# Hybrid transformer block: gated convolution, causal attention, gated feed-forward, residuals

A Trainium2 kernel in Tile, and a series of changes to it. Each change is traced through the code, then its result is given.

The kernel walks a list of weight slots, four per chunk of 1024 rows, and each slot holds two 128-row blocks of 512 columns. Weights are loaded into five `raw` buffers, split into a rounded high part and a remainder by ScalarE and VectorE or GpSimd, and multiplied by `mm3` as three TensorE products per block into PSUM tiles of tag `mm` (four banks). The lists `pre`, `jobs`, `post` and `late` place the remaining work at fixed points of later slots: normalisation, gates, depthwise convolution refills, attention heads and transposes through the two banks of tag `tr`. Tile's slot waits and semaphores order producers against consumers, while `tc.manual_schedule()` leaves the order of issue to the code.

## The inputs

The reference program's inputs, by name, type and shape:

~~~text
x: float32 [1, 256, 1024]
norm1_g: float32 [1, 1024]
w_in: float32 [1, 1024, 7168]
dw_w: float32 [1, 31, 1024]
dw_b: float32 [1, 1024]
conv_ln_g: float32 [1, 1024]
conv_ln_b: float32 [1, 1024]
w_conv_out: float32 [1, 1024, 1024]
q_norm_g: float32 [1, 128]
k_norm_g: float32 [1, 128]
w_attn_out: float32 [1, 1024, 1024]
w_out: float32 [1, 1024, 1024]
norm2_g: float32 [1, 1024]
w_ffn_gate: float32 [1, 1024, 2816]
w_ffn_up: float32 [1, 1024, 2816]
w_ffn_down: float32 [1, 2816, 1024]
~~~

## The kernel

This version passes the check below.

~~~python
from collections import defaultdict
from contextlib import ExitStack
import concourse.bass as bass
import concourse.tile as tile
from concourse import mybir
from concourse.masks import make_identity
from concourse._compat import with_exitstack
F32 = mybir.dt.float32
F32R = mybir.dt.float32r
BF16 = mybir.dt.bfloat16
AF = mybir.ActivationFunctionType
ALU = mybir.AluOpType
PSUM = bass.MemoryType.PSUM
P = 128
D = 1024
S = 256
T = S // P
H = 8
KC = 31
FF = 2816
KD = D // P
KF = FF // P
CW = 512
G = 2
EPS = 1e-6
BIG = 1e30
N_DW = KD * KC
C_DB, C_LG, C_LB, C_G2 = (KD * i for i in range(4))
C_QG = 4 * KD
C_KG = C_QG + 1
C_DW = C_KG + 1
N_PAR = C_DW + N_DW
RAW_BUFS = 5
POOL_FROM, POOL_TO = 12, 60
POOL_EVERY = 2
SPL_BUFS = 8
AHEAD = 6
HEAD_STEP = (0, 3, 6, 9)
HEAD_TURN = ((1, 2, 3, 4), (1, 2, 4, 5))
SLOT = 2.6
LOW_PART = 1.14
TAP = 0.4
TAP_ALONE = 0.53
LAG = 1.0
REFILL = 2
LEAD = 12
WARM = 10
XG = 16
TABLE_SLOT = 57
class Chunk:
    def __init__(self, name, w, lhs, nk, done):
        self.name, self.w, self.lhs, self.nk, self.done = name, w, lhs, nk, done
        self.acc = None
@with_exitstack
def hybrid_block(ctx: ExitStack, tc: tile.TileContext, x, xT, par, w_in, w_co, w_ao, w_o, w_gu, w_dn, out):
    nc = tc.nc
    cst = ctx.enter_context(tc.tile_pool(name="cst", bufs=1))
    wp = ctx.enter_context(tc.tile_pool(name="wp", bufs=1))
    t8 = ctx.enter_context(tc.tile_pool(name="t8", bufs=2))
    sm = ctx.enter_context(tc.tile_pool(name="sm", bufs=2))
    ps = ctx.enter_context(tc.tile_pool(name="ps", bufs=1, space=PSUM))
    early = ctx.enter_context(ExitStack())
    ea = early.enter_context(tc.tile_pool(name="ea", bufs=1))
    ctx.enter_context(tc.manual_schedule())
    def bank(name, *shape):
        return ps.tile([P, *shape], F32, tag="tr", bufs=2, name=name)
    slots = []
    pre, jobs, post, late = (defaultdict(list) for _ in range(4))
    busy = defaultdict(int)
    pe_side, dve_side = defaultdict(float), defaultdict(float)
    def add(*chunks):
        n = chunks[0].nk // G
        parts = [range(n)] if len(chunks) == 1 else [range(n // 2), range(n // 2, n)]
        for part in parts:
            for c in chunks:
                slots.extend((c, g) for g in part)
    raw, hi, lo = {}, {}, {}
    at = {"dma": 0, "split": 0}
    def parts(i):
        return [slice(j, j + 1) for j in range(G)] if i < 3 else [slice(0, G)]
    def stream_dma(upto):
        while at["dma"] < min(upto, len(slots)):
            i = at["dma"]
            c, g = slots[i]
            raw[i] = wp.tile([P, G, CW], F32, tag="raw", bufs=RAW_BUFS, name=f"raw{i}")
            for part in parts(i):
                if i == 0:
                    load_x(part.start, part.stop)
                (nc.sync if i or part.start else nc.scalar).dma_start(raw[i][:, part, :], c.w[g][:, part, :])
                between(i, part)
            at["dma"] += 1
    def on_pool(i):
        return POOL_FROM <= i < POOL_TO and i % POOL_EVERY == POOL_EVERY - 1
    def stream_split(upto):
        while at["split"] < min(upto, len(slots)):
            i = at["split"]
            hi[i] = wp.tile([P, G, CW], F32R, tag="whi", bufs=SPL_BUFS, name=f"whi{i}")
            lo[i] = wp.tile([P, G, CW], F32R, tag="wlo", bufs=SPL_BUFS, name=f"wlo{i}")
            r = raw.pop(i)
            eng = nc.gpsimd if on_pool(i) else nc.vector
            for part in parts(i):
                if i == 0:
                    split_x(part.start)
                nc.scalar.copy(hi[i][:, part, :], r[:, part, :])
                eng.tensor_sub(lo[i][:, part, :], r[:, part, :], hi[i][:, part, :].bitcast(F32))
            at["split"] += 1
    def pair(name):
        return (
            t8.tile([P, KD, S], F32R, tag="t8h", name=name + "h"),
            t8.tile([P, KD, S], F32R, tag="t8l", name=name + "l"),
        )
    def mm3(c, i, g, t, acc=None, cols=slice(0, CW), first=0, last=None):
        xh, xl = c.lhs()
        acc = c.acc[t] if acc is None else acc
        last = c.nk - 1 if last is None else last
        tok = slice(t * P, (t + 1) * P)
        for j in range(G):
            k = g * G + j
            nc.tensor.matmul(acc, xh[:, k, tok], hi[i][:, j, cols], start=(k == first), stop=False)
            nc.tensor.matmul(acc, xl[:, k, tok], hi[i][:, j, cols], start=False, stop=False)
            nc.tensor.matmul(acc, xh[:, k, tok], lo[i][:, j, cols], start=False, stop=(k == last))
    prm = cst.tile([P, N_PAR], F32, name="prm")
    xt = ea.tile([P, XG + KD * S], F32, tag="vs", name="xt")
    xs = cst.tile([P, T, D], F32, name="xs")
    warm = cst.tile([P, P], BF16, name="warm")
    nc.vector.memset(warm, 0.0)
    tiny = cst.tile([P, 1], F32, name="tiny")
    def load_table(func):
        nc.scalar.activation(tiny, warm[:, :1], func)
    wps = bank("wps", 4, P)
    for _ in range(WARM):
        nc.tensor.matmul(wps, warm, warm[:, None, :].to_broadcast([P, 4, P]), start=True, stop=True)
    ident = cst.tile([P, P], F32, name="ident")
    make_identity(nc, ident)
    ones = cst.tile([P, 1], F32, name="ones")
    nc.gpsimd.memset(ones, 1.0)
    mhalf = cst.tile([P, 8], F32, name="mhalf")
    nc.gpsimd.memset(mhalf, -0.5)
    mone = cst.tile([P, T], F32, name="mone")
    nc.gpsimd.memset(mone, -1.0)
    dist = cst.tile([P, 3, P], F32, name="dist")
    for b, base in ((0, 0), (1, -P), (2, 0)):
        nc.gpsimd.iota(dist[:, b, :], pattern=[[1, P]], base=base, channel_multiplier=-1,
                       allow_small_or_imprecise_dtypes=True)
    for b in (0, 2):
        nc.gpsimd.affine_select(out=dist[:, b, :], in_=dist[:, b, :], compare_op=ALU.is_ge, fill=-BIG,
                                base=0, pattern=[[-1, P]], channel_multiplier=1)
    def rsqrt_mean(o, ss, n, width):
        nc.gpsimd.tensor_scalar(o, ss, 1.0 / n, EPS, op0=ALU.mult, op1=ALU.add)
        nc.gpsimd.tensor_tensor(o, o, mhalf[:, :width], op=ALU.pow)
    xg, aoT, yT, mT, hT = {}, {}, {}, {}, {}
    rstd = cst.tile([P, T], F32, name="rstd")
    rhalf = cst.tile([P, T], F32, name="rhalf")
    rstd2 = cst.tile([P, T], F32, name="rstd2")
    gqs = cst.tile([P, 1], F32, name="gqs")
    def r1(t):
        return rstd[:, t : t + 1]
    cacc, ca = {}, {}
    yt = {}
    bst = sm.tile([P, T, 4, 6], F32, bufs=1, name="bst")
    mv = sm.tile([P, T, 2], F32, bufs=1, name="mv")
    lr = sm.tile([P, T], F32, bufs=1, name="lr")
    chains = [{"j": None, "k": 0, "next": b} for b in range(2)]
    load = {"pe": 0.0, "dve": 0.0, "turn": 0}
    def clear(ch):
        j = ch["next"]
        cv = ch["cv"] = ps.tile([P, KC - 1 + S], F32, tag=f"cv{j % 2}", bufs=1, name=f"cv{j}")
        nc.vector.memset(cv[:, : KC - 1], 0.0)
    def refill(ch):
        j, cv = ch["next"], ch["cv"]
        for t in range(T):
            nc.tensor.transpose(cv[:, KC - 1 + t * P : KC - 1 + (t + 1) * P],
                                ca[j // 2][:, t, (j % 2) * P : (j % 2 + 1) * P], ident)
        cacc[j] = ea.tile([P, S], F32, tag="cacc", bufs=4, name=f"cacc{j}")
        ch["j"], ch["k"], ch["next"] = j, 0, j + 2
    def conv_tap(ch):
        j, k = ch["j"], ch["k"]
        w = prm[:, C_DW + j * KC + k : C_DW + j * KC + k + 1]
        src = ch["cv"][:, k : k + S]
        if k == 0:
            nc.vector.tensor_scalar(cacc[j], src, w, prm[:, C_DB + j : C_DB + j + 1], op0=ALU.mult, op1=ALU.add)
        else:
            nc.vector.scalar_tensor_tensor(cacc[j], src, w, cacc[j], op0=ALU.mult, op1=ALU.add)
        ch["k"] += 1
    def run_taps(slot, until):
        while load["dve"] + TAP <= until:
            live = [ch for ch in chains if ch["j"] is not None]
            if not live:
                return
            load["turn"] += 1
            ch = live[load["turn"] % len(live)]
            if len(live) > 1 and load["turn"] % 3 == 0:
                a, b = chains
                lead = (a["j"] - b["j"] + 1) // 2 * KC + a["k"] - b["k"]
                aim = 0 if a["j"] == KD - 2 else LEAD
                ch = a if lead < aim else b if lead > aim else ch
            conv_tap(ch)
            load["dve"] += TAP if len(live) > 1 else TAP_ALONE
            if ch["k"] == KC:
                j, ch["j"] = ch["j"], None
                want_refill(slot, ch)
                if j % 2:
                    last = j == KD - 1
                    at_ = slot + 3
                    if not last and not busy[slot + REFILL]:
                        at_ = slot + REFILL
                    while not last and busy[at_] > 1:
                        at_ += 1
                    (post if at_ == slot + REFILL else jobs)[at_].append(lambda p=j // 2: norm_stats(p))
                    busy[at_] += at_ != slot + REFILL
                    pe_side[at_] += 0.45
                    dve_side[at_] += 0.7
                    if last:
                        for i in range(4):
                            jobs[at_ + 2 + i // 2].append(lambda i=i: norm_back(2 * i))
    def want_refill(slot, ch):
        j = ch["next"]
        if j < KD and j // 2 in ca:
            clear(ch)
            slot += REFILL
            (jobs if busy[slot] else post)[slot].append(lambda: refill(ch))
            pe_side[slot] += 0.25
            dve_side[slot] += 0.1
    def conv_done(p):
        def done(slot, acc):
            first = slot + (2 if p == 0 else 1)
            def gate():
                a = ea.tile([P, T, 256], F32, tag="ca", bufs=4, name=f"ca{p}")
                for t in range(T):
                    sg = sm.tile([P, 256], F32, tag="e0", name=f"csg{p}{t}")
                    nc.scalar.activation(sg, acc[t][:, :256], AF.Sigmoid, scale=r1(t))
                    nc.vector.scalar_tensor_tensor(a[:, t, :], acc[t][:, 256:], r1(t), sg, op0=ALU.mult, op1=ALU.mult)
                ca[p] = a
                for ch in chains:
                    if ch["j"] is None and ch["next"] // 2 == p:
                        clear(ch)
                        (jobs[first + 2] if p == 0 else post[first]).append(lambda ch=ch: refill(ch))
            pre[first].append(gate)
            dve_side[first] += 0.8
        return done
    def norm_stats(p):
        if not yt:
            yt[0] = ea.tile([P, T, D], F32, tag="yt", name="yt")
        tr = bank(f"ytr{p}", T, 256)
        for t in range(T):
            for j in range(2):
                nc.tensor.transpose(tr[:, t, j * P : (j + 1) * P], cacc[2 * p + j][:, t * P : (t + 1) * P], ident)
        nc.scalar.copy(yt[0][:, :, p * 256 : (p + 1) * 256], tr)
        for t in range(T):
            nc.vector.bn_stats(bst[:, t, p, :], tr[:, t, :])
        if p == KD // 2 - 1:
            norm_scale()
    def norm_scale():
        for t in range(T):
            nc.vector.bn_aggr(mv[:, t, :], bst[:, t])
        rsqrt_mean(lr, mv[:, :, 1], 1, T)
        for t in range(T):
            nc.vector.tensor_scalar(yt[0][:, t, :], yt[0][:, t, :], mv[:, t, 0:1], lr[:, t : t + 1],
                                    op0=ALU.subtract, op1=ALU.mult)
    def norm_back(k2):
        if not yT:
            yT[0] = pair("y")
        yh, yl = yT[0]
        tr = bank(f"yb{k2}", 2, S)
        sl = sm.tile([P, 2, S], F32, tag="u", name=f"sl{k2}")
        for j in range(2):
            for t in range(T):
                nc.tensor.transpose(tr[:, j, t * P : (t + 1) * P],
                                    yt[0][:, t, (k2 + j) * P : (k2 + j + 1) * P], ident)
        for j in range(2):
            k = k2 + j
            nc.scalar.activation(sl[:, j, :], tr[:, j, :], AF.Silu, bias=prm[:, C_LB + k : C_LB + k + 1],
                                 scale=prm[:, C_LG + k : C_LG + k + 1])
        nc.scalar.copy(yh[:, k2 : k2 + 2, :], sl)
        nc.vector.tensor_sub(yl[:, k2 : k2 + 2, :], sl, yh[:, k2 : k2 + 2, :].bitcast(F32))
    vs = {}
    qk = {}
    def normed(name, b):
        def done(slot, acc):
            st = {}
            def squares(t):
                if t == 0:
                    st["sq"] = sm.tile([P, T, 4], F32, tag="sq", name="sq")
                sq = st["sq"]
                for h in range(4):
                    junk = sm.tile([P, P], F32, tag="junk", name="junk")
                    nc.scalar.activation(junk, acc[t][:, h * P : (h + 1) * P], AF.Square, scale=r1(t),
                                         accum_out=sq[:, t, h : h + 1])
            def root():
                m = st["m"] = sm.tile([P, T, 4], F32, tag="m", name="m")
                rsqrt_mean(m.rearrange("p t h -> p (t h)"), st["sq"].rearrange("p t h -> p (t h)"), P, 8)
                for t in range(T):
                    nc.gpsimd.tensor_scalar_mul(m[:, t, :], m[:, t, :], r1(t))
            def scale(t):
                if t == 0:
                    qk[name, b] = ea.tile([P, T, CW], F32, tag=name, name=f"{name}{b}")
                o = qk[name, b]
                for h in range(4):
                    nc.scalar.activation(o[:, t, h * P : (h + 1) * P], acc[t][:, h * P : (h + 1) * P], AF.Copy,
                                         scale=st["m"][:, t, h : h + 1])
            late[slot + 1].append(lambda: squares(0))
            late[slot + 2].append(lambda: squares(1))
            late[slot + 2].append(root)
            late[slot + 3].append(lambda: scale(0))
            pre[slot + 4].append(lambda: scale(1))
        return done
    def v_done(b):
        def done(slot, acc):
            def evac(t):
                if not vs:
                    vs[0] = ea.tile([P, T, D], F32, tag="vs", name="vs")
                nc.scalar.activation(vs[0][:, t, b * CW : (b + 1) * CW], acc[t], AF.Copy, scale=r1(t))
            late[slot + 1].append(lambda: evac(0))
            late[slot + 2].append(lambda: evac(1))
            at_ = [slot + 2 + i for i in HEAD_STEP]
            for i in range(4):
                head(slot + HEAD_TURN[b][i], at_[i], at_[i + 1] + 4 if i < 3 else at_[i] + 5, 4 * b + i)
        return done
    def head(first, slot, end, h):
        hs = slice((h % 4) * P, (h % 4 + 1) * P)
        vh = slice(h * P, (h + 1) * P)
        halves = ((0, slice(0, 1)), (1, slice(1, 3)))
        s = {}
        def turn():
            tq = bank(f"tq{h}", 4, P)
            for i, n in enumerate("qk"):
                for t in range(T):
                    nc.tensor.transpose(tq[:, 2 * i + t, :], qk[n, h // 4][:, t, hs], ident)
            s["q"] = sm.tile([P, S], F32, tag="qT", bufs=4, name=f"qT{h}")
            s["k"] = sm.tile([P, S], F32, tag="kT", bufs=4, name=f"kT{h}")
            nc.scalar.activation(s["q"], tq[:, 0:2, :], AF.Copy, scale=gqs)
            nc.scalar.activation(s["k"], tq[:, 2:4, :], AF.Copy, scale=prm[:, C_KG : C_KG + 1])
        def score():
            s["bias"] = sm.tile([P, 3, P], F32, tag="bias", name=f"bias{h}")
            nc.gpsimd.tensor_scalar_mul(s["bias"], dist, 2.0 ** (-8.0 * (h + 1) / H))
            s["sc"] = bank(f"sc{h}", 4, P)
            nc.tensor.matmul(s["sc"][:, 1:3, :], s["q"][:, P:], s["k"], start=True, stop=True)
            nc.tensor.matmul(s["sc"][:, 0, :], s["q"][:, :P], s["k"][:, :P], start=True, stop=True)
            most()
        def most():
            s["nmx"] = sm.tile([P, T], F32, tag="nmx", name=f"nmx{h}")
            for t, b in halves:
                nc.vector.tensor_tensor_reduce(s["bias"][:, b, :], s["sc"][:, b, :], s["bias"][:, b, :], scale=-1.0,
                                               scalar=3.0e38, op0=ALU.add, op1=ALU.min,
                                               accum_out=s["nmx"][:, t : t + 1])
        def expo():
            p = s["p"] = sm.tile([P, 3, P], F32, tag="p", name=f"p{h}")
            den = s["den"] = sm.tile([P, T], F32, tag="den", name=f"den{h}")
            for t, b in halves:
                nc.scalar.activation(p[:, b, :], s["bias"][:, b, :], AF.Exp, bias=s["nmx"][:, t : t + 1], scale=-1.0,
                                     accum_out=den[:, t : t + 1])
            nc.gpsimd.tensor_tensor(den, den, mone, op=ALU.pow)
        def divide():
            for t, b in halves:
                nc.scalar.activation(s["p"][:, b, :], s["p"][:, b, :], AF.Copy, scale=s["den"][:, t : t + 1])
        def turn_p():
            tp = bank(f"tp{h}", 4, P)
            for i in range(3):
                nc.tensor.transpose(tp[:, i, :], s["p"][:, i, :], ident)
            s["pT"] = sm.tile([P, 3, P], F32, tag="pT", name=f"pT{h}")
            nc.scalar.copy(s["pT"], tp[:, 0:3, :])
        def values():
            if not aoT:
                aoT[0] = pair("ao")
            pv = bank(f"pv{h}", S)
            nc.tensor.matmul(pv, vs[0][:, 0, vh], s["pT"][:, 0:2, :], start=True, stop=False)
            nc.tensor.matmul(pv[:, P:], vs[0][:, 1, vh], s["pT"][:, 2, :], start=False, stop=True)
            nc.scalar.copy(aoT[0][0][:, h, :], pv)
            nc.vector.tensor_sub(aoT[0][1][:, h, :], pv, aoT[0][0][:, h, :].bitcast(F32))
        for i in (first, slot, slot + 4, end):
            busy[i] += 1
        pe_side[first] += 0.45
        pe_side[slot] += 0.65
        pe_side[slot + 4] += 0.35
        pe_side[end] += 0.65
        dve_side[slot] += 0.7
        dve_side[end] += 0.35
        jobs[slot].insert(0, score)
        jobs[first].append(turn)
        pre[slot + 2].append(expo)
        pre[slot + 3].append(divide)
        jobs[slot + 4].append(turn_p)
        jobs[end].append(values)
    sgs = ea.tile([P, 2, T, D], F32, tag="sgs", name="sgs")
    mg = sgs[:, 1]
    def gate_done(i, b):
        def done(slot, acc):
            def evac():
                for t in range(T):
                    nc.scalar.activation(sgs[:, i, t, b * CW : (b + 1) * CW], acc[t], AF.Tanh,
                                         scale=rhalf[:, t : t + 1])
            pre[slot + 1].append(evac)
        return done
    def attn_done(b):
        cols = slice(b * CW, (b + 1) * CW)
        def done(slot, acc):
            def evac():
                for t in range(T):
                    nc.vector.scalar_tensor_tensor(mg[:, t, cols], mg[:, t, cols], 1.0, acc[t],
                                                   op0=ALU.add, op1=ALU.mult)
            late[slot + 1].append(evac)
        return done
    def merge_done(b):
        cols = slice(b * CW, (b + 1) * CW)
        def done(slot, acc):
            def evac():
                for t in range(T):
                    u = sm.tile([P, CW], F32, tag="u", name=f"u{b}{t}")
                    nc.vector.scalar_tensor_tensor(u, sgs[:, 0, t, cols], 1.0, acc[t], op0=ALU.add, op1=ALU.mult)
                    nc.vector.tensor_add(mg[:, t, cols], mg[:, t, cols], u)
            def turn():
                if not mT:
                    mT[0] = pair("m")
                mh, ml = mT[0]
                for k2 in (4 * b, 4 * b + 2):
                    tr = bank(f"mtr{k2}", 2, S)
                    for j in range(2):
                        for t in range(T):
                            nc.tensor.transpose(tr[:, j, t * P : (t + 1) * P],
                                                mg[:, t, (k2 + j) * P : (k2 + j + 1) * P], ident)
                    nc.scalar.activation(mh[:, k2 : k2 + 2, :], tr, AF.Copy, scale=0.5)
                    nc.vector.scalar_tensor_tensor(ml[:, k2 : k2 + 2, :], tr, 0.5, mh[:, k2 : k2 + 2, :].bitcast(F32),
                                                   op0=ALU.mult, op1=ALU.subtract)
            pre[slot + 1].append(evac)
            jobs[slot + 2].append(turn)
        return done
    s2 = sm.tile([P, 128], F32, bufs=1, name="s2")[:, : 2 * T].rearrange("p (t b) -> p t b", b=2)
    def out_done(b):
        cols = slice(b * CW, (b + 1) * CW)
        def done(slot, acc):
            def evac():
                for t in range(T):
                    nc.vector.tensor_add(xs[:, t, cols], xs[:, t, cols], acc[t])
            def turn():
                if not hT:
                    hT[0] = pair("h")
                hh, hl = hT[0]
                for k2 in (4 * b, 4 * b + 2):
                    tr = bank(f"htr{k2}", 2, S)
                    for j in range(2):
                        for t in range(T):
                            nc.tensor.transpose(tr[:, j, t * P : (t + 1) * P],
                                                xs[:, t, (k2 + j) * P : (k2 + j + 1) * P], ident)
                    for j in range(2):
                        k = k2 + j
                        g = prm[:, C_G2 + k : C_G2 + k + 1]
                        nc.scalar.activation(hh[:, k, :], tr[:, j, :], AF.Copy, scale=g)
                        nc.vector.scalar_tensor_tensor(hl[:, k, :], tr[:, j, :], g, hh[:, k, :].bitcast(F32),
                                                       op0=ALU.mult, op1=ALU.subtract)
            def squares():
                for t in range(T):
                    junk = sm.tile([P, CW], F32, tag="u", name="junk2")
                    nc.scalar.activation(junk, xs[:, t, cols], AF.Square, accum_out=s2[:, t, b : b + 1])
                if b:
                    nc.vector.tensor_add(rstd2, s2[:, :, 0], s2[:, :, 1])
                    rsqrt_mean(rstd2, rstd2, D, T)
            pre[slot + 1].append(evac)
            jobs[slot + 2].append(turn)
            late[slot + 2].append(squares)
        return done
    ff = {}
    def ffn_done(c):
        def done(slot, acc):
            f = {}
            def gate():
                for t in range(T):
                    r = rstd2[:, t : t + 1]
                    sg = sm.tile([P, 256], F32, tag="e0", name=f"fs{c}{t}")
                    nc.scalar.activation(sg, acc[t][:, :256], AF.Silu, scale=r)
                    f[t] = sm.tile([P, 256], F32, tag="e1", name=f"f{c}{t}")
                    nc.vector.scalar_tensor_tensor(f[t], acc[t][:, 256:], r, sg, op0=ALU.mult, op1=ALU.mult)
            def turn():
                if not ff:
                    early.close()
                    late_pool = ctx.enter_context(tc.tile_pool(name="ff", bufs=1))
                    ff[0] = (late_pool.tile([P, KF, S], F32R, name="fh"), late_pool.tile([P, KF, S], F32R, name="fl"))
                fh, fl = ff[0]
                k2 = slice(2 * c, 2 * c + 2)
                tr = bank(f"ftr{c}", 2, S)
                for j in range(2):
                    for t in range(T):
                        nc.tensor.transpose(tr[:, j, t * P : (t + 1) * P], f[t][:, j * P : (j + 1) * P], ident)
                nc.scalar.copy(fh[:, k2, :], tr)
                nc.vector.tensor_sub(fl[:, k2, :], tr, fh[:, k2, :].bitcast(F32))
            pre[slot + 1].append(gate)
            jobs[slot + 2].append(turn)
        return done
    def store(b, t, acc, cols=slice(0, CW)):
        to = slice(b * CW + cols.start, b * CW + cols.stop)
        o = sm.tile([P, cols.stop - cols.start], F32, tag="u", name=f"o{b}{t}{cols.start}")
        nc.vector.tensor_add(o, acc, xs[:, t, to])
        nc.sync.dma_start(out[t * P : (t + 1) * P, to], o)
    def down_done(b):
        def done(slot, acc):
            if b == 0:
                late[slot + 1].append(lambda: [store(b, t, acc[t]) for t in range(T)])
        return done
    for p in range(KD // 2):
        add(Chunk(f"conv{p}", w_in[p], lambda: xg[0], KD, conv_done(p)))
    for b in range(2):
        add(Chunk(f"q{b}", w_in[4 + b], lambda: xg[0], KD, normed("q", b)))
        add(Chunk(f"k{b}", w_in[6 + b], lambda: xg[0], KD, normed("k", b)))
        add(Chunk(f"v{b}", w_in[8 + b], lambda: xg[0], KD, v_done(b)))
    for i in range(2):
        for b in range(2):
            add(Chunk(f"g{i}{b}", w_in[10 + 2 * i + b], lambda: xg[0], KD, gate_done(i, b)))
    for b in range(2):
        add(Chunk(f"ao{b}", w_ao[b], lambda: aoT[0], KD, attn_done(b)))
    add(*(Chunk(f"co{b}", w_co[b], lambda: yT[0], KD, merge_done(b)) for b in range(2)))
    add(*(Chunk(f"wo{b}", w_o[b], lambda: mT[0], KD, out_done(b)) for b in range(2)))
    ffn = [Chunk(f"gu{c}", w_gu[c], lambda: hT[0], KD, ffn_done(c)) for c in range(FF // 256)]
    add(*ffn[:2])
    for c in ffn[2:]:
        add(c)
    for b in range(2):
        add(Chunk(f"dn{b}", w_dn[b], lambda: ff[0], KF, down_done(b)))
    xg[0] = pair("xg")
    def xk(k0, k1):
        return xt[:, XG + k0 * S : XG + k1 * S].rearrange("p (k s) -> p k s", s=S)
    def load_x(k0, k1):
        cols = slice(XG + k0 * S if k0 else 0, XG + k1 * S)
        nc.sync.dma_start(xt[:, cols], xT[:, cols])
    def between(i, part):
        if i == 0:
            if part.stop == G:
                load_x(2, 4)
        elif i < KD // 2 - 1 and part.stop == G:
            load_x(2 * i + 2, 2 * i + 4)
    def split_x(k):
        g, one = xt[:, k : k + 1], slice(k, k + 1)
        nc.scalar.activation(xg[0][0][:, one, :], xk(k, k + 1), AF.Copy, scale=g)
        nc.vector.scalar_tensor_tensor(xg[0][1][:, one, :], xk(k, k + 1), g, xg[0][0][:, one, :].bitcast(F32),
                                       op0=ALU.mult, op1=ALU.subtract)
    stream_dma(AHEAD)
    load_table(AF.Sigmoid)
    sq = ea.tile([P, 2, S], F32, tag="yt", name="sq0")
    def square(q):
        if q == 0:
            nc.scalar.activation(sq, xk(0, 2), AF.Square)
            return
        s = sm.tile([P, 2, S], F32, tag="u", name=f"xsq{q}")
        nc.scalar.activation(s, xk(2 * q, 2 * q + 2), AF.Square)
        nc.gpsimd.tensor_add(sq, sq, s)
        if q == KD // 2 - 1:
            nc.gpsimd.tensor_add(sq[:, 0, :], sq[:, 0, :], sq[:, 1, :])
    for i in range(6):
        stream_split(i + 1)
        for k in (2 * i + 2, 2 * i + 3):
            if k < KD:
                split_x(k)
        if i >= 2:
            square(i - 2)
    def first_norm():
        ss = bank("ss", T)
        for t in range(T):
            nc.tensor.matmul(ss[:, t : t + 1], sq[:, 0, t * P : (t + 1) * P], ones, start=True, stop=True)
        nc.vector.tensor_scalar(rstd, ss, 1.0 / D, EPS, op0=ALU.mult, op1=ALU.add)
        nc.gpsimd.tensor_tensor(rstd, rstd, mhalf[:, :T], op=ALU.pow)
        nc.gpsimd.tensor_scalar_mul(rhalf, rstd, 0.5)
        nc.gpsimd.tensor_scalar_mul(gqs, prm[:, C_QG : C_QG + 1], float(P) ** -0.5)
    post[4].append(first_norm)
    late[0].append(lambda: nc.scalar.dma_start(prm, par))
    late[16].append(lambda: nc.scalar.dma_start(xs, x.rearrange("(t p) d -> p t d", p=P)))
    late[TABLE_SLOT].append(lambda: load_table(AF.Silu))
    n = len(slots)
    tail = 3
    split_k = KF - tail * G
    for slot, (c, g) in enumerate(slots):
        for job in pre.pop(slot, ()):
            job()
        if g == 0:
            c.acc = [ps.tile([P, CW], F32, tag="mm", bufs=4, name=f"{c.name}_{t}") for t in range(T)]
        if slot < n - tail:
            mm3(c, slot, g, 0)
        stream_dma(slot + AHEAD + RAW_BUFS)
        stream_split(slot + AHEAD)
        for job in jobs.pop(slot, ()):
            job()
        if slot < n - tail:
            mm3(c, slot, g, 1, last=split_k - 1 if c is slots[-1][0] else None)
            if slot == n - tail - 1:
                nc.vector.tensor_add(xs[:, 1, D - CW :], xs[:, 1, D - CW :], c.acc[1])
            for job in post.pop(slot, ()):
                job()
        elif slot == n - 1:
            for i in range(tail):
                mm3(c, n - tail + i, g - tail + 1 + i, 0)
            store(1, 0, c.acc[0])
            for part in range(2):
                cols = slice(part * CW // 2, (part + 1) * CW // 2)
                end = bank(f"end{part}", CW // 2)
                for i in range(tail):
                    mm3(c, n - tail + i, g - tail + 1 + i, 1, end, cols, first=split_k)
                store(1, 1, end, cols)
        load["pe"] += SLOT + pe_side.get(slot, 0.0)
        load["dve"] = max(load["dve"], load["pe"] - SLOT) + (0.0 if on_pool(slot + AHEAD) else LOW_PART) + dve_side.get(slot, 0.0)
        for job in late.pop(slot, ()):
            job()
        run_taps(slot, load["pe"] + LAG)
        if g == c.nk // G - 1:
            c.done(slot, c.acc)
    assert not (pre or jobs or post or late)
def kernel(**inputs):
    import numpy as np
    import concourse.bacc as bacc
    from concourse.bass_utils import run_bass_kernel_spmd
    def cols(w):
        k, n = w.shape
        return w.reshape(k // (G * P), G, P, n // CW, CW).transpose(3, 0, 2, 1, 4)
    def vec(v):
        return v.reshape(-1, P).T
    i = {name: np.asarray(a) for name, a in inputs.items()}
    x = i["x"].reshape(S, D)
    gate, up = i["w_ffn_gate"][0], i["w_ffn_up"][0]
    gu = np.stack([gate.reshape(D, FF // 256, 256), up.reshape(D, FF // 256, 256)], axis=2).reshape(D, 2 * FF)
    dw = i["dw_w"][0].reshape(KC, KD, P).transpose(2, 1, 0).reshape(P, N_DW)
    par = np.concatenate([vec(i[n][0]) for n in (
        "dw_b", "conv_ln_g", "conv_ln_b", "norm2_g", "q_norm_g", "k_norm_g")] + [dw], axis=1)
    w_in = i["w_in"][0]
    cu, cg = (w_in[:, j * D : (j + 1) * D].reshape(D, KD // 2, 256) for j in range(2))
    conv = np.stack([cg, cu], axis=2).reshape(D, 2 * D)
    w_in = np.concatenate([conv, w_in[:, 2 * D :]], axis=1)
    arrays = {
        "x": x,
        "xT": np.concatenate([vec(i["norm1_g"]), np.zeros((P, XG - KD), np.float32),
                              x.T.reshape(KD, P, S).transpose(1, 0, 2).reshape(P, KD * S)], axis=1),
        "par": par,
        "w_in": cols(w_in),
        "w_co": cols(i["w_conv_out"][0]),
        "w_ao": cols(i["w_attn_out"][0]),
        "w_o": cols(i["w_out"][0]),
        "w_gu": cols(gu),
        "w_dn": cols(i["w_ffn_down"][0]),
    }
    nc = bacc.Bacc("TRN2", target_bir_lowering=False, num_devices=1)
    feed, args = {}, []
    for name, a in arrays.items():
        a = np.ascontiguousarray(a)
        feed[f"in_{name}"] = a
        args.append(nc.dram_tensor(f"in_{name}", a.shape, mybir.dt.from_np(a.dtype), kind="ExternalInput").ap())
    o = nc.dram_tensor("out_0", (S, D), F32, kind="ExternalOutput").ap()
    with tile.TileContext(nc) as tc:
        hybrid_block(tc, *args, o)
    r = run_bass_kernel_spmd(nc, [feed], core_ids=[0])
    return r.results[0]["out_0"].reshape(1, S, D)
~~~

## The check

Each version is built for the chip and then run in the instruction-level simulator with its race detector on. The run must end, and the outputs must be finite and agree with the reference within bounds. A version can fail by a data race (a PSUM bank conflict among them), a semaphore race, a deadlock, NaN or inf, wrong values, a read of memory that it has not written, or a refusal by the build. The simulator fills memory that was never written with NaN and refuses most reads of bytes that still belong to an earlier tile. Tile gives a tile its slot at its first write; tiles of one tag take their slots in the order in which the code first writes them, while other ready work may be reordered; a deadlock over slots is found when the kernel is built.

## Change 1, to the kernel above

~~~diff
--- before.py
+++ after.py
@@ -127,13 +127,12 @@
     tiny = cst.tile([P, 1], F32, name="tiny")
     def load_table(func):
         nc.scalar.activation(tiny, warm[:, :1], func)
-    wps = bank("wps", 4, P)
+    load_table(AF.Sigmoid)
+    wps = bank("wps", CW)
     for _ in range(WARM):
-        nc.tensor.matmul(wps, warm, warm[:, None, :].to_broadcast([P, 4, P]), start=True, stop=True)
+        nc.tensor.matmul(wps, warm[:, :P], warm, start=True, stop=True)
     ident = cst.tile([P, P], F32, name="ident")
     make_identity(nc, ident)
-    ones = cst.tile([P, 1], F32, name="ones")
-    nc.gpsimd.memset(ones, 1.0)
     mhalf = cst.tile([P, 8], F32, name="mhalf")
     nc.gpsimd.memset(mhalf, -0.5)
     mone = cst.tile([P, T], F32, name="mone")
@@ -189,11 +188,6 @@
                 return
             load["turn"] += 1
             ch = live[load["turn"] % len(live)]
-            if len(live) > 1 and load["turn"] % 3 == 0:
-                a, b = chains
-                lead = (a["j"] - b["j"] + 1) // 2 * KC + a["k"] - b["k"]
-                aim = 0 if a["j"] == KD - 2 else LEAD
-                ch = a if lead < aim else b if lead > aim else ch
             conv_tap(ch)
             load["dve"] += TAP if len(live) > 1 else TAP_ALONE
             if ch["k"] == KC:
@@ -202,23 +196,21 @@
                 if j % 2:
                     last = j == KD - 1
                     at_ = slot + 3
-                    if not last and not busy[slot + REFILL]:
-                        at_ = slot + REFILL
                     while not last and busy[at_] > 1:
                         at_ += 1
-                    (post if at_ == slot + REFILL else jobs)[at_].append(lambda p=j // 2: norm_stats(p))
-                    busy[at_] += at_ != slot + REFILL
+                    busy[at_] += 1
+                    jobs[at_].append(lambda p=j // 2: norm_stats(p))
                     pe_side[at_] += 0.45
                     dve_side[at_] += 0.7
                     if last:
                         for i in range(4):
-                            jobs[at_ + 2 + i // 2].append(lambda i=i: norm_back(2 * i))
+                            (post if i % 2 else jobs)[at_ + 2 + i // 2].append(lambda i=i: norm_back(2 * i))
     def want_refill(slot, ch):
         j = ch["next"]
         if j < KD and j // 2 in ca:
             clear(ch)
             slot += REFILL
-            (jobs if busy[slot] else post)[slot].append(lambda: refill(ch))
+            post[slot].append(lambda: refill(ch))
             pe_side[slot] += 0.25
             dve_side[slot] += 0.1
     def conv_done(p):
@@ -312,11 +304,10 @@
                 nc.scalar.activation(vs[0][:, t, b * CW : (b + 1) * CW], acc[t], AF.Copy, scale=r1(t))
             late[slot + 1].append(lambda: evac(0))
             late[slot + 2].append(lambda: evac(1))
-            at_ = [slot + 2 + i for i in HEAD_STEP]
             for i in range(4):
-                head(slot + HEAD_TURN[b][i], at_[i], at_[i + 1] + 4 if i < 3 else at_[i] + 5, 4 * b + i)
-        return done
-    def head(first, slot, end, h):
+                head(slot + 1 + i, slot + 2 + HEAD_STEP[b][i], 4 * b + i)
+        return done
+    def head(first, slot, h):
         hs = slice((h % 4) * P, (h % 4 + 1) * P)
         vh = slice(h * P, (h + 1) * P)
         halves = ((0, slice(0, 1)), (1, slice(1, 3)))
@@ -332,10 +323,10 @@
             nc.scalar.activation(s["k"], tq[:, 2:4, :], AF.Copy, scale=prm[:, C_KG : C_KG + 1])
         def score():
             s["bias"] = sm.tile([P, 3, P], F32, tag="bias", name=f"bias{h}")
-            nc.gpsimd.tensor_scalar_mul(s["bias"], dist, 2.0 ** (-8.0 * (h + 1) / H))
+            nc.scalar.mul(s["bias"], dist, 2.0 ** (-8.0 * (h + 1) / H))
             s["sc"] = bank(f"sc{h}", 4, P)
+            nc.tensor.matmul(s["sc"][:, 0, :], s["q"][:, :P], s["k"][:, :P], start=True, stop=True)
             nc.tensor.matmul(s["sc"][:, 1:3, :], s["q"][:, P:], s["k"], start=True, stop=True)
-            nc.tensor.matmul(s["sc"][:, 0, :], s["q"][:, :P], s["k"][:, :P], start=True, stop=True)
             most()
         def most():
             s["nmx"] = sm.tile([P, T], F32, tag="nmx", name=f"nmx{h}")
@@ -515,31 +506,28 @@
     for b in range(2):
         add(Chunk(f"dn{b}", w_dn[b], lambda: ff[0], KF, down_done(b)))
     xg[0] = pair("xg")
-    def xk(k0, k1):
-        return xt[:, XG + k0 * S : XG + k1 * S].rearrange("p (k s) -> p k s", s=S)
     def load_x(k0, k1):
-        cols = slice(XG + k0 * S if k0 else 0, XG + k1 * S)
-        nc.sync.dma_start(xt[:, cols], xT[:, cols])
+        nc.sync.dma_start(xt[:, k0:k1, :], xT[:, k0:k1, :])
     def between(i, part):
         if i == 0:
+            load_x(part.start, part.stop)
             if part.stop == G:
                 load_x(2, 4)
         elif i < KD // 2 - 1 and part.stop == G:
             load_x(2 * i + 2, 2 * i + 4)
     def split_x(k):
-        g, one = xt[:, k : k + 1], slice(k, k + 1)
-        nc.scalar.activation(xg[0][0][:, one, :], xk(k, k + 1), AF.Copy, scale=g)
-        nc.vector.scalar_tensor_tensor(xg[0][1][:, one, :], xk(k, k + 1), g, xg[0][0][:, one, :].bitcast(F32),
+        g = xt[:, k, S:]
+        nc.scalar.activation(xg[0][0][:, k, :], xt[:, k, :S], AF.Copy, scale=g)
+        nc.vector.scalar_tensor_tensor(xg[0][1][:, k, :], xt[:, k, :S], g, xg[0][0][:, k, :].bitcast(F32),
                                        op0=ALU.mult, op1=ALU.subtract)
     stream_dma(AHEAD)
-    load_table(AF.Sigmoid)
     sq = ea.tile([P, 2, S], F32, tag="yt", name="sq0")
     def square(q):
         if q == 0:
-            nc.scalar.activation(sq, xk(0, 2), AF.Square)
+            nc.scalar.activation(sq, xt[:, :2, :S], AF.Square)
             return
         s = sm.tile([P, 2, S], F32, tag="u", name=f"xsq{q}")
-        nc.scalar.activation(s, xk(2 * q, 2 * q + 2), AF.Square)
+        nc.scalar.activation(s, xt[:, 2 * q : 2 * q + 2, :S], AF.Square)
         nc.gpsimd.tensor_add(sq, sq, s)
         if q == KD // 2 - 1:
             nc.gpsimd.tensor_add(sq[:, 0, :], sq[:, 0, :], sq[:, 1, :])
@@ -550,6 +538,8 @@
                 split_x(k)
         if i >= 2:
             square(i - 2)
+    ones = cst.tile([P, 1], F32, name="ones")
+    nc.gpsimd.memset(ones, 1.0)
     def first_norm():
         ss = bank("ss", T)
         for t in range(T):
@@ -622,8 +612,7 @@
     w_in = np.concatenate([conv, w_in[:, 2 * D :]], axis=1)
     arrays = {
         "x": x,
-        "xT": np.concatenate([vec(i["norm1_g"]), np.zeros((P, XG - KD), np.float32),
-                              x.T.reshape(KD, P, S).transpose(1, 0, 2).reshape(P, KD * S)], axis=1),
+        "xT": np.concatenate([x.T, i["norm1_g"].reshape(D, 1)], axis=1).reshape(KD, P, S + 1).transpose(1, 0, 2),
         "par": par,
         "w_in": cols(w_in),
         "w_co": cols(i["w_conv_out"][0]),
~~~

The change moves the Sigmoid table load and `ones`, reshapes the warm-up matmul, indexes `xt` in three dimensions with an (S + 1)-wide `xT`, and simplifies the tap, refill and head schedules. Two things are to be checked: whether `warm` and `xt`, as declared, have the shapes that the matmul into `wps` and `load_x` need, and whether `HEAD_STEP` has the structure that `HEAD_STEP[b][i]` needs.

`warm = cst.tile([P, P], BF16, name="warm")` is outside the diff, so `warm` has 128 columns. The new `wps = bank("wps", CW)` has 512. In `nc.tensor.matmul(wps, warm[:, :P], warm, start=True, stop=True)` the moving operand is `warm` itself. It streams 128 columns and gives one output column for each, while the output names 512. The shapes disagree on the first of the `WARM` calls.

`xt` carries a second fault. It is still declared `[P, XG + KD * S]`, two dimensions, while `load_x` now writes `xt[:, k0:k1, :]`, three. That line is reached only through `stream_dma(AHEAD)`, far below the warm-up loop.

`HEAD_STEP = (0, 3, 6, 9)` is also unchanged, so `HEAD_STEP[b]` is an integer and `[i]` cannot index it. `v_done` gets there only when `v0` ends in slot 27. The body of `head` also still names `end`, which is no longer a parameter. The kernel is traced from top to bottom, so the build stops at the warm-up matmul before it meets any of these.

Verdict: the build refuses it.

Result: the version was refused by the build.

~~~text
AssertionError: matmul output free dimension mismatch: expected 128 (rhs free dimension), but got 512
  line 632, in kernel: hybrid_block(tc, *args, o)
  line 133, in hybrid_block: nc.tensor.matmul(wps, warm[:, :P], warm, start=True, stop=True)
~~~

## Change 2, to the kernel above

~~~diff
--- before.py
+++ after.py
@@ -36,7 +36,6 @@
 SPL_BUFS = 8
 AHEAD = 6
 HEAD_STEP = (0, 3, 6, 9)
-HEAD_TURN = ((1, 2, 3, 4), (1, 2, 4, 5))
 SLOT = 2.6
 LOW_PART = 1.14
 TAP = 0.4
@@ -295,9 +294,9 @@
                 if t == 0:
                     qk[name, b] = ea.tile([P, T, CW], F32, tag=name, name=f"{name}{b}")
                 o = qk[name, b]
-                for h in range(4):
-                    nc.scalar.activation(o[:, t, h * P : (h + 1) * P], acc[t][:, h * P : (h + 1) * P], AF.Copy,
-                                         scale=st["m"][:, t, h : h + 1])
+                heads = lambda a: a.rearrange("p (h e) -> p h e", e=P)
+                nc.gpsimd.tensor_tensor(heads(o[:, t, :]), heads(acc[t]), st["m"][:, t, :, None].to_broadcast([P, 4, P]),
+                                        op=ALU.mult)
             late[slot + 1].append(lambda: squares(0))
             late[slot + 2].append(lambda: squares(1))
             late[slot + 2].append(root)
@@ -314,7 +313,7 @@
             late[slot + 2].append(lambda: evac(1))
             at_ = [slot + 2 + i for i in HEAD_STEP]
             for i in range(4):
-                head(slot + HEAD_TURN[b][i], at_[i], at_[i + 1] + 4 if i < 3 else at_[i] + 5, 4 * b + i)
+                head(at_[i - 1] if i else slot + 1, at_[i], at_[i + 1] + 4 if i < 3 else at_[i] + 5, 4 * b + i)
         return done
     def head(first, slot, end, h):
         hs = slice((h % 4) * P, (h % 4 + 1) * P)
~~~

The change scales q and k with one `nc.gpsimd.tensor_tensor` per token tile instead of four ScalarE activations, and ties each later head's `turn` to the previous head's score slot. Two things are to be checked: whether every operand of that instruction, `acc[t]` included, lies in memory its engine can access, and whether the single-buffered `qk` tiles are released by `turn` before the next `scale` must complete.

`c.acc` is made by `ps.tile([P, CW], F32, tag="mm", bufs=4, ...)`, and `ps` is opened with `space=PSUM`. `normed` receives that list as `acc`. The new instruction is `nc.gpsimd.tensor_tensor(heads(o[:, t, :]), heads(acc[t]), ...)`. Its output `o` comes from `ea` and its multiplier `st["m"]` from `sm`, both in SBUF, but its first input is the matmul bank. `rearrange` only changes the view, so the operand stays in PSUM. The Trainium skill, page "PSUM — Partial Sum Buffer", states that GpSimd has no access to PSUM and that an operation of this kind fails verification.

For the `qk` tiles, `q0` is last read by the `turn` of head 3. With `at_` = 29, 32, 35, 38 that job stands in `jobs[35]`, on TensorE, ahead of slot 36, where `v1` first needs the banks that `scale` for `q1` must empty. The wait of `late[34]` can therefore end.

`q0` ends in slot 19, so `late[22]` issues the first `scale`. The build refuses the kernel there.

Verdict: the build refuses it.

Result: the version was refused by the build.

~~~text
ValueError: I-780 (InstTensorTensor): ins[0], tensor 'q0_0_594', is in PSUM, which the Pool engine (nc.gpsimd) cannot read or write, and the compiler refuses it. Issue this instruction on nc.vector or nc.scalar, or give it a tensor in SBUF
  line 642, in kernel: hybrid_block(tc, *args, o)
  line 597, in hybrid_block: job()
  line 303, in <lambda>: late[slot + 3].append(lambda: scale(0))
  line 298, in scale: nc.gpsimd.tensor_tensor(heads(o[:, t, :]), heads(acc[t]), st["m"][:, t, :, None].to_broadcast([P, 4, P]),
~~~

## Change 3, to the kernel above

~~~diff
--- before.py
+++ after.py
@@ -36,7 +36,6 @@
 SPL_BUFS = 8
 AHEAD = 6
 HEAD_STEP = (0, 3, 6, 9)
-HEAD_TURN = ((1, 2, 3, 4), (1, 2, 4, 5))
 SLOT = 2.6
 LOW_PART = 1.14
 TAP = 0.4
@@ -314,7 +313,7 @@
             late[slot + 2].append(lambda: evac(1))
             at_ = [slot + 2 + i for i in HEAD_STEP]
             for i in range(4):
-                head(slot + HEAD_TURN[b][i], at_[i], at_[i + 1] + 4 if i < 3 else at_[i] + 5, 4 * b + i)
+                head(at_[i - 1] if i else slot + 1, at_[i], at_[i + 1] + 4 if i < 3 else at_[i] + 5, 4 * b + i)
         return done
     def head(first, slot, end, h):
         hs = slice((h % 4) * P, (h % 4 + 1) * P)
~~~

The change removes `HEAD_TURN` and schedules each later head's `turn` in the slot of the previous head's `score`. Two things are to be checked: whether the last `turn` that reads `qk["q", 0]` can run while `scale` for `q1` waits for that single buffer, and whether `score` and `turn` in one slot can both obtain their banks of tag `tr`.

`v0` ends in slot 27, so `at_` is 29, 32, 35, 38 and the four turns stand in slots 28, 29, 32 and 35. `q1` ends in slot 31, so its `scale(0)` is in `late[34]`. It waits for the one buffer of tag `q` until head 3's `turn` in `jobs[35]` has read `q0`. That `turn` is TensorE work. Ahead of it in slot 35 stand `mm3` for `k1`, whose weights were split in slot 30, and head 2's `score`, whose `q` and `k` were copied in slot 32. None of these needs the waiting `scale`. `v1` asks for the `mm` banks of `q1` only in slot 36, behind the `turn`.

`jobs[slot].insert(0, score)` puts `sc2` before `tq3` in slot 35, and tag `tr` has two banks. Earlier banks are emptied inside their own jobs, such as `tp0` in slot 33 by `nc.scalar.copy`, all ahead of `late[34]`. `sc2` takes one bank and `tq3` the other, so the transposes run even while `most` still waits. `q0` is then released and `scale` proceeds.

Verdict: it passes the check.

Result: the version passed the check.

## Change 4, on top of change 3

~~~diff
--- before.py
+++ after.py
@@ -35,7 +35,7 @@
 POOL_EVERY = 2
 SPL_BUFS = 8
 AHEAD = 6
-HEAD_STEP = (0, 3, 6, 9)
+HEAD_STEP = ((0, 4, 8, 12), (3, 6, 9, 12))
 SLOT = 2.6
 LOW_PART = 1.14
 TAP = 0.4
@@ -311,9 +311,9 @@
                 nc.scalar.activation(vs[0][:, t, b * CW : (b + 1) * CW], acc[t], AF.Copy, scale=r1(t))
             late[slot + 1].append(lambda: evac(0))
             late[slot + 2].append(lambda: evac(1))
-            at_ = [slot + 2 + i for i in HEAD_STEP]
+            at_ = [slot + 2 + i for i in HEAD_STEP[b]]
             for i in range(4):
-                head(at_[i - 1] if i else slot + 1, at_[i], at_[i + 1] + 4 if i < 3 else at_[i] + 5, 4 * b + i)
+                head(at_[i - 1] if i else at_[0] - 1, at_[i], at_[i + 1] + 4 if i < 3 else at_[i] + 5, 4 * b + i)
         return done
     def head(first, slot, end, h):
         hs = slice((h % 4) * P, (h % 4 + 1) * P)
@@ -503,8 +503,7 @@
     for i in range(2):
         for b in range(2):
             add(Chunk(f"g{i}{b}", w_in[10 + 2 * i + b], lambda: xg[0], KD, gate_done(i, b)))
-    for b in range(2):
-        add(Chunk(f"ao{b}", w_ao[b], lambda: aoT[0], KD, attn_done(b)))
+    add(*(Chunk(f"ao{b}", w_ao[b], lambda: aoT[0], KD, attn_done(b)) for b in range(2)))
     add(*(Chunk(f"co{b}", w_co[b], lambda: yT[0], KD, merge_done(b)) for b in range(2)))
     add(*(Chunk(f"wo{b}", w_o[b], lambda: mT[0], KD, out_done(b)) for b in range(2)))
     ffn = [Chunk(f"gu{c}", w_gu[c], lambda: hT[0], KD, ffn_done(c)) for c in range(FF // 256)]
~~~

The change gives each half of the heads its own `HEAD_STEP` row, starts each first `turn` one slot before its `score`, and interleaves the two `ao` chunks. Two things are to be checked: whether `scale` for `q1` can obtain the `qk` buffer and free its `mm` banks before the tensor engine needs them for `v1`, and whether `values` writes every head of `aoT` before its `ao` slot reads it.

With row (0, 4, 8, 12), `v0`'s `at_` is 29, 33, 37, 41, so head 3's `turn` stands in `jobs[37]`. `scale(0)` of `q1` stands in `late[34]`, and tag `q` has one buffer, held by `q0` until that `turn` reads it. The four `mm` banks hold `q1` and `k1`, two each. `v1`'s first matmul, in slot 36, needs a bank of `q1`, which `scale` must read first.

The Trainium skill, page "TensorE: Matmul & The Clock Gate", has matmuls start in program order, a transpose being one, and ScalarE in strict FIFO. So `turn` waits behind the `v1` matmul, the matmul for `scale`, `scale` for `q0`, and `q0` for `turn`. Nor can `turn` move forward: in `jobs[37]` its bank follows those of `score`, `values` and `turn_p`, and ScalarE must empty that of `values`. The weight splits of slot 35 also stand behind `scale`, so all five `raw` buffers stay full.

`values` for heads 4 to 7 stands in slots 51, 54, 57 and 58. `ao0` reads them in slots 60 and 61, so that order holds.

Verdict: it deadlocks.

Result: the version deadlocked.

~~~text
DeadlockException: Deadlock detected!
Tile q1_1201 (needed by I-1202, InstActivation from kernel.py::298) is waiting for a slot of tag 'q' of pool 'ea' (bufs=1); all of that tag's slots are held by q0_779.
Tile raw45_1226 (needed by I-1227, InstDMACopy from kernel.py::88) is waiting for a slot of tag 'raw' of pool 'wp' (bufs=5); all of that tag's slots are held by raw40_1040, raw41_1066, raw42_1097, raw43_1128, raw44_1189.
Tile v1_0_1245 (needed by I-1247, InstMatmult from kernel.py::118) is waiting for a slot of tag 'mm' of pool 'ps' (bufs=4); all of that tag's slots are held by k1_0_1089, k1_1_1090, q1_0_953, q1_1_954.
If the tiles on a line above must be live at the same time, raise bufs= for their tag or give some of them another tag.
  line 640, in kernel: with tile.TileContext(nc) as tc:
~~~

## Change 5, on top of change 3

~~~diff
--- before.py
+++ after.py
@@ -36,6 +36,7 @@
 SPL_BUFS = 8
 AHEAD = 6
 HEAD_STEP = (0, 3, 6, 9)
+HEAD_TURN = ((1, 2, 3, 4), (1, 2, 4, 5))
 SLOT = 2.6
 LOW_PART = 1.14
 TAP = 0.4
@@ -294,9 +295,9 @@
                 if t == 0:
                     qk[name, b] = ea.tile([P, T, CW], F32, tag=name, name=f"{name}{b}")
                 o = qk[name, b]
-                for h in range(4):
-                    nc.scalar.activation(o[:, t, h * P : (h + 1) * P], acc[t][:, h * P : (h + 1) * P], AF.Copy,
-                                         scale=st["m"][:, t, h : h + 1])
+                heads = lambda a: a.rearrange("p (h e) -> p h e", e=P)
+                nc.gpsimd.tensor_tensor(heads(o[:, t, :]), heads(acc[t]), st["m"][:, t, :, None].to_broadcast([P, 4, P]),
+                                        op=ALU.mult)
             late[slot + 1].append(lambda: squares(0))
             late[slot + 2].append(lambda: squares(1))
             late[slot + 2].append(root)
~~~

The change replaces the four ScalarE activations in `scale` with one broadcast `nc.gpsimd.tensor_tensor` per token tile and adds a `HEAD_TURN` constant. Two things are to be checked: whether the `qk` buffer of the first heads is released by their `turn` jobs without waiting on work behind the new instruction, and whether `acc[t]` lies in memory that the instruction's engine can read.

`HEAD_TURN` is defined, but `v_done` still computes `at_[i - 1] if i else slot + 1`, so no line reads it. The turns of heads 0 to 3 stand in slots 28, 29, 32 and 35, and `scale(0)` of `q1` in `late[34]`. The last `turn` needs `q0`, `k0` and a `tr` bank. Ahead of it on TensorE are `mm3`, whose `lo[35]` GpSimd wrote in slot 30, and head 2's two score matmuls, which read `s["q"]` and `s["k"]`. Head 2's `bias` product does queue on GpSimd behind the new instruction, but only `most` reads it. `sc2` can keep one of the two banks while `tq3` takes the other, so `q0` is released.

`acc[t]` is a tile of tag `mm` from `ps`, opened with `space=PSUM`, and `heads` only gives it another view. The new `nc.gpsimd.tensor_tensor` takes it as first input. The Trainium skill, page "PSUM — Partial Sum Buffer", says that GpSimd can neither read nor write PSUM. The first such instruction is issued for `q0` in `late[22]`, and the build refuses it.

Verdict: the build refuses it.

Result: the version was refused by the build.

~~~text
ValueError: I-780 (InstTensorTensor): ins[0], tensor 'q0_0_594', is in PSUM, which the Pool engine (nc.gpsimd) cannot read or write, and the compiler refuses it. Issue this instruction on nc.vector or nc.scalar, or give it a tensor in SBUF
  line 643, in kernel: hybrid_block(tc, *args, o)
  line 598, in hybrid_block: job()
  line 304, in <lambda>: late[slot + 3].append(lambda: scale(0))
  line 299, in scale: nc.gpsimd.tensor_tensor(heads(o[:, t, :]), heads(acc[t]), st["m"][:, t, :, None].to_broadcast([P, 4, P]),
~~~

## Change 6, on top of change 3

~~~diff
--- before.py
+++ after.py
@@ -35,14 +35,13 @@
 POOL_EVERY = 2
 SPL_BUFS = 8
 AHEAD = 6
-HEAD_STEP = (0, 3, 6, 9)
+HEAD_STEP = ((0, 3, 6, 9), (0, 3, 5, 7))
 SLOT = 2.6
 LOW_PART = 1.14
 TAP = 0.4
 TAP_ALONE = 0.53
 LAG = 1.0
 REFILL = 2
-LEAD = 12
 WARM = 10
 XG = 16
 TABLE_SLOT = 57
@@ -83,9 +82,7 @@
             c, g = slots[i]
             raw[i] = wp.tile([P, G, CW], F32, tag="raw", bufs=RAW_BUFS, name=f"raw{i}")
             for part in parts(i):
-                if i == 0:
-                    load_x(part.start, part.stop)
-                (nc.sync if i or part.start else nc.scalar).dma_start(raw[i][:, part, :], c.w[g][:, part, :])
+                nc.sync.dma_start(raw[i][:, part, :], c.w[g][:, part, :])
                 between(i, part)
             at["dma"] += 1
     def on_pool(i):
@@ -188,11 +185,6 @@
                 return
             load["turn"] += 1
             ch = live[load["turn"] % len(live)]
-            if len(live) > 1 and load["turn"] % 3 == 0:
-                a, b = chains
-                lead = (a["j"] - b["j"] + 1) // 2 * KC + a["k"] - b["k"]
-                aim = 0 if a["j"] == KD - 2 else LEAD
-                ch = a if lead < aim else b if lead > aim else ch
             conv_tap(ch)
             load["dve"] += TAP if len(live) > 1 else TAP_ALONE
             if ch["k"] == KC:
@@ -201,12 +193,10 @@
                 if j % 2:
                     last = j == KD - 1
                     at_ = slot + 3
-                    if not last and not busy[slot + REFILL]:
-                        at_ = slot + REFILL
                     while not last and busy[at_] > 1:
                         at_ += 1
-                    (post if at_ == slot + REFILL else jobs)[at_].append(lambda p=j // 2: norm_stats(p))
-                    busy[at_] += at_ != slot + REFILL
+                    busy[at_] += 1
+                    jobs[at_].append(lambda p=j // 2: norm_stats(p))
                     pe_side[at_] += 0.45
                     dve_side[at_] += 0.7
                     if last:
@@ -217,7 +207,7 @@
         if j < KD and j // 2 in ca:
             clear(ch)
             slot += REFILL
-            (jobs if busy[slot] else post)[slot].append(lambda: refill(ch))
+            post[slot].append(lambda: refill(ch))
             pe_side[slot] += 0.25
             dve_side[slot] += 0.1
     def conv_done(p):
@@ -311,11 +301,10 @@
                 nc.scalar.activation(vs[0][:, t, b * CW : (b + 1) * CW], acc[t], AF.Copy, scale=r1(t))
             late[slot + 1].append(lambda: evac(0))
             late[slot + 2].append(lambda: evac(1))
-            at_ = [slot + 2 + i for i in HEAD_STEP]
             for i in range(4):
-                head(at_[i - 1] if i else slot + 1, at_[i], at_[i + 1] + 4 if i < 3 else at_[i] + 5, 4 * b + i)
-        return done
-    def head(first, slot, end, h):
+                head(slot + 1 + i, slot + 2 + HEAD_STEP[b][i], 4 * b + i)
+        return done
+    def head(first, slot, h):
         hs = slice((h % 4) * P, (h % 4 + 1) * P)
         vh = slice(h * P, (h + 1) * P)
         halves = ((0, slice(0, 1)), (1, slice(1, 3)))
@@ -331,7 +320,7 @@
             nc.scalar.activation(s["k"], tq[:, 2:4, :], AF.Copy, scale=prm[:, C_KG : C_KG + 1])
         def score():
             s["bias"] = sm.tile([P, 3, P], F32, tag="bias", name=f"bias{h}")
-            nc.gpsimd.tensor_scalar_mul(s["bias"], dist, 2.0 ** (-8.0 * (h + 1) / H))
+            nc.scalar.mul(s["bias"], dist, 2.0 ** (-8.0 * (h + 1) / H))
             s["sc"] = bank(f"sc{h}", 4, P)
             nc.tensor.matmul(s["sc"][:, 1:3, :], s["q"][:, P:], s["k"], start=True, stop=True)
             nc.tensor.matmul(s["sc"][:, 0, :], s["q"][:, :P], s["k"][:, :P], start=True, stop=True)
@@ -366,20 +355,20 @@
             nc.tensor.matmul(pv[:, P:], vs[0][:, 1, vh], s["pT"][:, 2, :], start=False, stop=True)
             nc.scalar.copy(aoT[0][0][:, h, :], pv)
             nc.vector.tensor_sub(aoT[0][1][:, h, :], pv, aoT[0][0][:, h, :].bitcast(F32))
-        for i in (first, slot, slot + 4, end):
+        for i in (first, slot, slot + 4, slot + 5):
             busy[i] += 1
         pe_side[first] += 0.45
         pe_side[slot] += 0.65
         pe_side[slot + 4] += 0.35
-        pe_side[end] += 0.65
+        pe_side[slot + 5] += 0.65
         dve_side[slot] += 0.7
-        dve_side[end] += 0.35
-        jobs[slot].insert(0, score)
+        dve_side[slot + 5] += 0.35
         jobs[first].append(turn)
+        jobs[slot].append(score)
         pre[slot + 2].append(expo)
         pre[slot + 3].append(divide)
         jobs[slot + 4].append(turn_p)
-        jobs[end].append(values)
+        jobs[slot + 5].append(values)
     sgs = ea.tile([P, 2, T, D], F32, tag="sgs", name="sgs")
     mg = sgs[:, 1]
     def gate_done(i, b):
~~~

The change issues all weight loads from `nc.sync`, drops the `load_x` call in `stream_dma`, simplifies tap and refill scheduling, and reschedules the heads with `values` five slots after `score`. Two things are to be checked: whether the `bias` and `p` buffers are free in time when heads follow two slots apart, and whether every column of `xt` that `split_x` and `square` read has been loaded.

For the second half `v_done` runs at slot 39, so scores stand in slots 41, 44, 46 and 48. `bias` and `p` have two buffers each. `bias` is last read by `expo`, two slots after `score`; head 7 takes head 5's buffer in slot 48, and head 5's `expo` stands in slot 46. `p` is written two slots after `score` and last read by `turn_p` four after. Head 7 writes in slot 50 and head 5's `turn_p` stands in slot 48. Both sets are free in time.

`load_x` is now called only from `between`. For `i == 0` that gives `load_x(2, 4)`, for 1 `load_x(4, 6)`, for 2 `load_x(6, 8)`. With `XG` = 16 and `S` = 256 these write columns 528 to 2063 of `xt`. Columns 0 to 527, the gains and the first two blocks, have no writer.

The first `stream_split(1)` calls `split_x(0)`, whose activation reads `xk(0, 1)`, columns 16 to 271, with the gain in column 0 as `scale`. All of these bytes are unwritten, so the read fails there; `square(0)` would read columns 16 to 527.

Verdict: it reads memory that it has not written, or goes out of bounds.

Result: the version read memory that it had not written, or went out of bounds.

~~~text
RuntimeError: Attempt to read data for sbuf tensor xt_76 (id: 7) accessed memory that's uninitialized
~~~
